# A change to a kernel

A Trainium2 kernel in raw Bass. Each change is traced through the code before it is run; then its result is given, and at the end why.

## The inputs

From the reference program:

~~~python
D_MODEL = 1024
BATCH = 1
SEQ = 256
DEPTH = 4
DEC_BATCH = 8
DEC_SEQ = 16
PAST_LEN = 128
CHUNK = 64
N_META = 16
N_MIXERS = 3
N_A = (DEPTH + N_MIXERS - 1) // N_MIXERS
N_B = (DEPTH + N_MIXERS - 2) // N_MIXERS
N_C = DEPTH // N_MIXERS
N_HEADS = 16
N_KV_HEADS = 4
HEAD_DIM = D_MODEL // N_HEADS
GROUP = N_HEADS // N_KV_HEADS
IDX_HEADS = 8
IDX_DIM = 64
TOP_K_MAX = 256
Q_BLOCK = 128
NEG_INF = -1e30
N_BUCKETS = 32
MAX_DISTANCE = 128
D_RNN = D_MODEL
LRU_BLOCKS = 4
LRU_BLOCK = D_RNN // LRU_BLOCKS
CONV_B = 4
LRU_C = 8.0
CONV_C = 3
D_FF = -(-8 * D_MODEL // (3 * 256)) * 256
RMS_EPS = 1e-6
kernel_name = "hybrid_dsa_rglru_shortconv_stream_step"
~~~

The reference program's inputs, by name, type and shape:

~~~text
x_prompt: float32 [1, 256, 1024]
x_sample: float32 [8, 16, 1024]
cache_k: float32 [2, 8, 128, 4, 64]
cache_v: float32 [2, 8, 128, 4, 64]
cache_kidx: float32 [2, 8, 128, 64]
state_h: float32 [1, 8, 1024]
state_conv_b: float32 [1, 8, 3, 1024]
state_conv_c: float32 [1, 8, 2, 1024]
meta_tokens: float32 [16, 1024]
rel_bias: float32 [32, 16]
norm_mix: float32 [4, 1024]
norm_ffn: float32 [4, 1024]
norm_final: float32 [1024]
a_wq: float32 [2, 1024, 1024]
a_wk: float32 [2, 1024, 256]
a_wv: float32 [2, 1024, 256]
a_wo: float32 [2, 1024, 1024]
a_wiq: float32 [2, 1024, 512]
a_wik: float32 [2, 1024, 64]
a_wiw: float32 [2, 1024, 8]
b_wy: float32 [1, 1024, 1024]
b_by: float32 [1, 1024]
b_wx: float32 [1, 1024, 1024]
b_bx: float32 [1, 1024]
b_conv_w: float32 [1, 4, 1024]
b_conv_b: float32 [1, 1024]
b_wr: float32 [1, 4, 256, 256]
b_br: float32 [1, 1024]
b_wi: float32 [1, 4, 256, 256]
b_bi: float32 [1, 1024]
b_lam: float32 [1, 1024]
b_wo: float32 [1, 1024, 1024]
b_bo: float32 [1, 1024]
c_win: float32 [1, 1024, 3072]
c_conv_w: float32 [1, 3, 1024]
c_wo: float32 [1, 1024, 1024]
f_wg: float32 [4, 1024, 2816]
f_wu: float32 [4, 1024, 2816]
f_wd: float32 [4, 2816, 1024]
~~~

## The kernel

This version passes the check below. Parts that the changes do not touch are left out, as marked.

~~~python
from contextlib import ExitStack
import numpy as np
import concourse.bass as bass
from concourse import mybir
F32 = mybir.dt.float32
F32R = mybir.dt.float32r
BF16 = mybir.dt.bfloat16
ALU = mybir.AluOpType
ACT = mybir.ActivationFunctionType
D = 1024
CH = D // 128
META, SEQ = 16, 256
# ... lines 13 to 27 left out
PAD_S = -TOPK_S % 8
ROUNDS_S = (TOPK_S + PAD_S) // 8
REL = NP_TOK - 1
RELW = REL + 128
TAKEN, INADM, DUMMY = -2.0 ** 127, -2.0 ** 126, 2.0 ** 126
MASKED = -1e30
RING = 4
AHEAD = 3
U_ATTN, U_REC, U_CONV, U_FFN = 25, 28, 32, 44 + 24
MIX = [U_ATTN, U_REC, U_CONV, U_ATTN]
UNIT0 = [sum(MIX[:l]) + l * U_FFN for l in range(DEPTH)]
NU = UNIT0[3] + MIX[3] + U_FFN
T_ATTN, T_REC, T_CONV, T_FFN = 33, 8 + 8 + 8, 24 + 8, 44 + 8
MIXT = [T_ATTN, T_REC, T_CONV, T_ATTN]
TILE0 = [sum(MIXT[:l]) + l * T_FFN for l in range(DEPTH)]
REC = [("x", 0), ("x", 1), ("x", 2), ("x", 3), ("x", 4), ("x", 5), ("g", 0), ("x", 6), ("x", 7), ("g", 1),
       ("y", 0), ("g", 2), ("y", 1), ("g", 3), ("y", 2), ("y", 3), ("y", 4), ("y", 5), ("y", 6), ("y", 7)]
# ... lines 45 to 51 stand in the diff
C_ID, C_DUP, C_D16, C_BSEL = 0, 128, 256, 272
NCONST = 280
BUCKET_FROM = [0, 1, 2, 3, 4, 5, 6, 7, 8, 12, 16, 23, 32, 46, 64, 91]
def bucket_runs():
    ends = BUCKET_FROM[1:] + [REL + 1]
    runs = []
    for b, (lo, hi) in enumerate(zip(BUCKET_FROM, ends)):
        runs.append((REL - hi + 1, hi - lo, b))
        if b and lo < 128:
            runs.append((REL + lo, min(hi, 128) - lo, 16 + b))
    return runs
XC_P, XC_S = 3 + NP_TOK, 3 + NQ
XCW = XC_P + NB * XC_S
CC_P, CC_S = 2 + NP_TOK, 2 + NQ
CCW = CC_P + NB * CC_S
LAYER_OF_A = [0, 3]
U_WO, U_WO_R = 17, 20
# ... lines 69 to 78 left out
GROUPS = [core_groups(a) for a in range(2)]
ITEMS = [[it for g in GROUPS[a] for it in g] for a in range(2)]
# ... lines 81 to 89 left out
def turn_uses(a):
    at, k = [], 0
    for its in GROUPS[a]:
        kind, _, what = its[0]
        for s in range(len(its)):
            if kind == "meta" or (kind == "prompt" and what[0]):
# ... lines 96 to 115 left out
def out_groups(a):
    og, k = [], 0
    for gp in range(2):
        for its in GROUPS[a]:
            kind, of, what = its[0]
            if of != gp:
                continue
            if kind == "prompt":
                og.append((k + what[0], what[2] == 2))
                k += 2 if what[0] and what[2] else 0
# ... lines 126 to 148 left out
def program(nc, w_all, x_t, params, consts, rel_t, st_b, st_h, st_c, ck_t, cki_t, cv,
            y_t, k_t, v_t, ki_t, h_o, cb_o, cc_o):
    ctx = ExitStack()
    with ctx:
# ... lines 153 to 171 left out
        def sem(name):
            return ctx.enter_context(nc.semaphore(name))
        x = sb("x", [128, CH, T])
        ra = cursor[0]
        a_hi, a_lo = sb("a_hi", [128, CH, T], F32R), sb("a_lo", [128, CH, T], F32R)
# ... lines 177 to 179 left out
        raw = sb("raw", [128, RING, 1024])
        w_hi, w_lo = sb("w_hi", [128, RING, 1024], F32R), sb("w_lo", [128, RING, 1024], F32R)
# ... lines 182 to 186 left out
        par = sb("par", [128, NPAR, CH])
# ... lines 188 to 214 left out
        R = Region(rh, hbytes)
# ... lines 216 to 229 left out
        R = Region(rb, buf_bytes)
# ... lines 231 to 244 left out
        R = Region(rtemp, 4 * T * 4)
# ... lines 246 to 252 left out
        R = Region(rh, hbytes)
        y_b = R.sb("y_b", [128, CH, T])
# ... lines 255 to 257 left out
        qq = R.sb("qq", [128, CH, T])
# ... lines 259 to 262 left out
        R = Region(rh, hbytes)
# ... lines 264 to 270 left out
        raw_in = [sem(f"raw_in{n}") for n in range(RING)]
        hi_ready = sem("hi_ready")
        lo_ready = sem("lo_ready")
# ... lines 274 to 285 left out
        in_x = [sem(f"in_x{n}") for n in range(CH // 2)]
        in_par, in_small, in_rel, in_cache = sem("in_par"), sem("in_small"), sem("in_rel"), sem("in_cache")
# ... lines 288 to 292 left out
        set_up = sem("set_up")
        consts_made = sem("consts_made")
        pool_set = sem("pool_set")
        rel_out = sem("rel_out")
        step = sem("step")
        y_out = sem("y_out")
        out_sem = sem("out_sem")
        aux_done = sem("aux_done")
        aux_ready = sem("aux_ready")
        sc_done = sem("sc_done")
        relu_done = sem("relu_done")
        summed = sem("summed")
        wsum_done = sem("wsum_done")
        masks = sem("masks")
        vt_done, vt_ready = sem("vt_done"), sem("vt_ready")
        lg_done, lg_ready = sem("lg_done"), sem("lg_ready")
        ex_done, pn_ready, biased_ready = sem("ex_done"), sem("pn_ready"), sem("biased_ready")
# ... lines 310 to 315 stand in the diff
        conv_ready, conv_hi = sem("conv_ready"), sem("conv_hi")
        gelu_ready, xb_ready = sem("gelu_ready"), sem("xb_ready")
        rows_set, tap_ready = sem("rows_set"), sem("tap_ready")
        xc_fed = sem("xc_fed")
        gate_out = sem("gate_out")
        th_ready, decays = sem("th_ready"), sem("decays")
        q_ready, sqrt_ready = sem("q_ready"), sem("sqrt_ready")
        h0_ready, xs_ready = sem("h0_ready"), sem("xs_ready")
        tail, yh_ready, hy_hi = sem("tail"), sem("yh_ready"), sem("hy_hi")
        hist = sem("hist")
        gated = sem("gated")
        gained = sem("gained")
        sq_in, part_sq = sem("sq_in"), sem("part_sq")
        last_sq = sem("last_sq")
        rows_out = sem("rows_out")
        y_ready = sem("y_ready")
        def width(item):
            kind, _, what = item
            return (KEYS_A, KEYS_B)[what[0]] if kind == "prompt" else KEYS_S if kind == "sample" else META
        def turned(item):
            kind, _, what = item
            if kind == "prompt":
                return [META, META + 128] if what[0] else [META]
# ... lines 339 to 345 left out
        def few_turned(a, g):
            kind, gp, what = GROUPS[a][g][0]
            t = pt[gp][buffer_of(a, g)]
            return t[:, 2, 384:512] if kind == "prompt" and what[0] else t[:, 1, 128:256]
# ... lines 350 to 355 left out
        def aff(i, k, c):
            return c if i is None else i * k + c
# ... lines 358 to 376 left out
        def out_views(a, g, dst):
            kind, gp, what = GROUPS[a][g][0]
# ... lines 379 to 381 left out
            if kind == "prompt":
                c = META + 128 * what[0]
                return [(ps[:, 0:512].rearrange("p (r q) -> p r q", r=4), dst[:, h, c:c + 128])]
            if kind == "sample":
                c = S0 + NQ * what
                return [(ps[rows[gi], :].rearrange("p (b1 b2 g r q) -> p g r b2 b1 q", b1=2, b2=2, g=2, r=4)[:, gi, :, b2],
                         dst[rows[gi], h, c:c + 64].rearrange("p r (b2 b1 q) -> p r b2 b1 q", b2=2, b1=2)[:, :, b2])
                        for gi in range(2) for b2 in range(2)]
            return [(ps[rows[gi], 64 * gi:64 * gi + 64].rearrange("p (r q) -> p r q", r=4), dst[rows[gi], h, 0:META])
                    for gi in range(2)]
        def backwards(v):
            n = v.shape[-1]
            return bass.AP(v.tensor, offset=v.offset + n - 1, ap=[list(v.ap[0]), [-1, n]])
        block = ctx.enter_context(nc.Block())
        @block.sync
        def _(sp):
            def load(i, u, k):
                s = u % RING
                if u >= RING:
# ... lines 401 to 406 stand in the diff
            for u in range(1, RING):
                load(None, u, 0)
            sp.dma_start(rel_sb[:], rel_t).then_inc(in_rel, 16)
            for dst, src in ((cst, consts), (stb, st_b), (sth, st_h), (stc, st_c)):
                sp.dma_start(dst[:], src).then_inc(in_small, 16)
            def stretch(u, end):
                loops = (end - u) // RING
                if loops:
                    with sp.Fori(0, loops) as i:
                        for j in range(RING):
                            load(i, u + j, RING)
                for v in range(u + loops * RING, end):
                    load(None, v, 0)
            def load_halves(w):
                for n in range(8):
                    u = w + n
                    sp.wait_ge(lo_ready, u - RING + 1)
                    m, c = w + 2 * (n % 4), 512 * (n // 4)
                    src = w_all[m:m + 2, :, c:c + 512].rearrange("o p n -> p o n")
                    sp.dma_start(raw[:, u % RING, :].rearrange("p (o n) -> p o n", o=2), src).then_inc(raw_in[u % RING], 16)
# ... lines 427 to 432 left out
            for m in (0, 4):
                sp.wait_ge(y_ready, m + 2)
                sp.dma_start(y_t[:, m:m + 2, :], yg[:, m:m + 2, META:T]).then_inc(y_out, 16)
            sp.wait_ge(y_out, 16 * 4)
        @block.gpsimd
        def _(pool):
# ... lines 439 to 460 left out
            def squares(n, m, tile):
                if tile is not None:
# ... lines 463 to 503 left out
            def recurrent(l):
# ... lines 505 to 508 left out
                pool.wait_ge(rows_set, 2)
                def tap(m):
                    pool.wait_ge(xb_ready, 2 * m + 2)
                    if m >= 2:
                        pool.wait_ge(conv_ready, m - 1)
                    n = XCW - 3
                    pool.tensor_scalar(cv1[:, m % 2, 0:n], xe[:, m, 0:n], par[:, P_CW, m:m + 1], par[:, P_CB, m:m + 1],
                                       ALU.mult, ALU.add).then_inc(tap_ready, 1)
                def restart(m):
                    pool.wait_ge(decays, 2 * m + 2)
                    first = a_r[:, m, S0:T].rearrange("p (b q) -> p b q", b=NB)[:, :, 0]
                    pool.tensor_tensor(h0a[:, m, :], first, sth[:, m, :], ALU.mult).then_inc(h0_ready, 1)
                    pool.wait_ge(h0_ready, 2 * m + 1)
                    pool.memset(first, 0.0).then_inc(h0_ready, 1)
                def scale(m):
                    pool.wait_ge(sqrt_ready, m + 1)
                    pool.tensor_tensor(xc[:, m, :], xc[:, m, :], qq[:, m, :], ALU.mult).then_inc(xs_ready, 1)
# ... lines 526 to 538 stand in the diff
                pool.dma_start(cb_o, hist_b[:]).then_inc(out_sem, 16)
                pool.dma_start(h_o, h_last).then_inc(out_sem, 16)
            zeros_of_scores()
            zeros_of_core()
            for v in few:
                pool.memset(v[:], 0.0).then_inc(pool_set, 1)
            pool.wait_ge(fed, CH)
            load_keys(0)
            pool.wait_ge(in_rel, 16)
            runs = bucket_runs()
            for c, n, b in runs:
                pool.tensor_copy(rel_row[:, RELW - c - n:RELW - c], rel_sb[:, b:b + 1].to_broadcast([16, n])).then_inc(pool_set, 1)
            pool.wait_ge(pool_set, 4 + len(runs))
            pool.dma_start(scratch, rel_row[:]).then_inc(rel_out, 16)
            pool.wait_ge(rel_out, 16)
            load_core(0)
            pool.wait_ge(ss_done, 1)
# ... lines 556 to 577 left out
                    pool.dma_start(v_t[a], v_f[:]).then_inc(out_sem, 16)
                    rows_of_core(a)
                if l == 1:
                    recurrent(l)
                if l == 2:
                    pool.wait_ge(conv_ready, 3 * CH)
                    pool.tensor_copy(hist_c[:], histories(ce, CC_P, CC_S, 2, 1 + NB)).then_inc(hist, 1)
                    pool.wait_ge(hist, 3)
                    pool.dma_start(cc_o, hist_c[:]).then_inc(out_sem, 16)
                for m in range(CH):
                    squares(2 * l + 1, m, TILE0[l] + MIXT[l] - CH + m)
                for m in range(CH - (l == DEPTH - 1)):
                    squares(2 * l + 2, m, TILE0[l] + MIXT[l] + 44 + m)
            n_out = OUTS[DEPTH - 1]
            pool.wait_ge(out_sem, 16 * n_out)
        @block.tensor
# ... lines 594 to 603 stand in the diff
                    pe.matmul(out, wh, hi[:, kc, c0:T], start=(first and n == 0), stop=False)
                    pe.matmul(out, wh, lo[:, kc, c0:T], start=False, stop=False)
                    mm = pe.matmul(out, wl, hi[:, kc, c0:T], start=False, stop=(last and n == len(blocks) - 1))
                    if done and n == len(blocks) - 1:
                        mm.then_inc(unit_used, 1)
                    elif half is not None and n == len(blocks) - 1:
                        mm.then_inc(half, 1)
                    if after is not None:
                        after(n)
            def bank_free(i, k, tile):
                if tile >= 4:
                    pe.wait_ge(evacuated, aff(i, k, tile - 3))
            full = [(b, b) for b in range(8)]
            def sum_squares(n):
                if n == 0:
                    pe.wait_ge(part_sq, CH - 1)
# ... lines 620 to 622 left out
            def project(l, u0, t0, n4, rhs, c0, fed_from, norm=None):
                if norm is not None:
# ... lines 625 to 634 left out
            def ffn(l):
                u0, t0 = UNIT0[l] + MIX[l], TILE0[l] + MIXT[l]
                project(l, u0, t0, 44 // 4, (a_hi, a_lo), C0[l], FED[l]["ffn"], 2 * l + 1)
# ... lines 638 to 645 left out
            def attention(l, a):
                u0, t0 = UNIT0[l], TILE0[l]
                inp = (a_hi, a_lo)
# ... lines 649 to 726 left out
                def dense(k, b):
                    u = u0 + 13 + k
                    if b == 0:
                        pe.wait_ge(lo_ready, u + 1)
# ... lines 731 to 741 left out
                    wh, wl = (w[:, u % RING, 128 * b:128 * b + 128] for w in (w_hi, w_lo))
# ... lines 743 to 764 left out
                def logits(n):
                    kind, gp, what = ITEMS[a][n]
                    keys = width(ITEMS[a][n])
                    if kind == "prompt":
                        if what[1] == 0:
# ... lines 770 to 772 left out
                    if kind == "sample":
                        b = what
# ... lines 775 to 801 left out
                def values(g):
                    kind, gp, what = GROUPS[a][g][0]
# ... lines 804 to 809 left out
                    if kind == "prompt":
                        col = 128 * what[2]
                        for i in range(2 if what[0] else 1):
# ... lines 813 to 822 left out
                    elif kind == "sample":
# ... lines 824 to 828 left out
                        mm = pe.matmul(ps[:], v_tok[:, 2 + what // 4, 128 * gp:128 * gp + 128], few_t[:], start=False, stop=True)
# ... lines 830 to 836 left out
                    for k, b in DENSE[a][n]:
                        dense(k, b)
                    if 0 <= n - LAG_TURN < N_IT[a]:
                        turn(n - LAG_TURN)
                    for g, e in enumerate(LAST[a]):
                        if e + LAG_PV == n:
                            values(g)
                pe.wait_ge(o_ready, OB[a] + N_OUT[a])
                pe.wait_ge(lg_ready, IB[a] + N_IT[a])
                for m in range(8):
                    j, u = 25 + m, u0 + 21 + m // 2
                    pe.wait_ge(evacuated, t0 + (j - 1 if m < 2 else j - 3))
                    unit(None, u, 0, [(4 * (m % 2) + b, 4 + b) for b in range(4)], (b_hi, b_lo), c0, bank[(t0 + j) % 4],
                         True, True, done=(m % 2 == 1), half=(first_done if m % 2 == 0 else None))
            def recurrent(l):
                u0, t0, f = UNIT0[l], TILE0[l], FED[l]
# ... lines 853 to 863 stand in the diff
                    tile = t0 + rec_unit(kind, m)[1]
                    bank_free(None, 0, tile)
                    unit(None, u0 + k, 0, full, (a_hi, a_lo), 0, bank[tile % 4], True, True, f["in"] if k == 0 else None)
                    if k == 0:
                        sum_squares(2 * l)
                for part in range(2):
                    for m in range(CH):
                        if part == 0 and m == 0:
                            pe.wait_ge(gate_out, 4 * 4)
                        if part == 0 and m >= 4:
                            pe.wait_ge(evacuated, t0 + 9 + m)
                        unit(None, u0 + 20 + 4 * part + m // 2, 0, [(4 * (m % 2) + b, 4 * part + b) for b in range(4)],
                             (b_hi, b_lo), 0, out_bank(t0, m), part == 0, part == 1, f["hy"] if m == 0 else None,
                             done=(m % 2 == 1), half=(first_done if part and m % 2 == 0 else None))
            def conv(l):
                u0, t0, f = UNIT0[l], TILE0[l], FED[l]
                project(l, u0, t0, 6, (a_hi, a_lo), 0, f["in"], 2 * l)
                project(l, u0 + 24, t0 + 24, 2, (b_hi, b_lo), 0, f["v"])
            pe.wait_ge(pool_set, 1)
            for _ in range(WARM_UP):
# ... lines 884 to 888 left out
            conv(2)
            ffn(2)
            attention(3, 1)
            ffn(3)
            pe.wait_ge(acc_ready, acc_count(8, CH - 1))
            for _ in range(TAIL_BUSY):
                pe.matmul(bank[7][:, 0:128], ones[:], ones[:], start=True, stop=True)
            pe.wait_ge(last_sq, 1)
            for c in range(3):
                for n, v in enumerate((sqsum, gate_s)):
                    mm = pe.matmul(bank[4][:, 8 * c:8 * c + 8], v[:, META + 128 * c:META + 128 * c + 128], ones[:, 0:8],
                                   start=(n == 0), stop=(n == 1))
            mm.then_inc(ss_done, 1)
            for _ in range(TAIL_BUSY):
                pe.matmul(bank[7][:, 0:128], ones[:], ones[:], start=True, stop=True)
            pe.wait_ge(last_sq, 2)
# ... lines 905 to 913 stand in the diff
                s = u % RING
                if u >= RING:
                    act.wait_ge(unit_used, aff(i, k, u - RING + 1))
                act.wait_ge(raw_in[s], aff(i, 4 * k, 16 * (u // RING + 1)))
                nc.scalar.activation(w_hi[:, s, :], raw[:, s, :], ACT.Copy).then_inc(hi_ready, 1)
            def normed(n, m, tile, dst, g):
                if tile is not None:
                    act.wait_ge(evacuated, tile + 1)
                nc.scalar.activation(dst[:, m, :], x[:, m, :], ACT.Copy, scale=par[:, g, m:m + 1]).then_inc(xhi, 1)
            tables = [-1]
            def table(func):
                tables[0] += 1
                nc.scalar.activation(warm[:, tables[0]:tables[0] + 1], ones[:, 0:1], func)
            def rms(n):
                if n == 0:
                    act.wait_ge(pool_set, 2)
                act.wait_ge(ss_done, n + 1)
                nc.scalar.activation(std[:], bank[4][:, 0:T], ACT.Sqrt, bias=eps_c[:], scale=1.0 / D).then_inc(std_ready, 1)
            def residual(l, u_end, tile, dst, g):
                table(ACT.Sqrt)
                for m in range(CH):
                    for u in range(u_end[m][0], u_end[m][1]):
                        split(None, 0, u + AHEAD)
                    if dst is not None:
                        normed(None, m, tile + m, dst, g)
                    elif g == P_NFIN:
                        act.wait_ge(evacuated, tile + m + 1)
                        nc.scalar.activation(yg[:, m, :], x[:, m, :], ACT.Copy, scale=par[:, g, m:m + 1]).then_inc(gained, 1)
            def residual_pairs(u, tile, dst, g):
                table(ACT.Sqrt)
                for m in range(0, CH, 2):
                    split(None, 0, u + m // 2 + AHEAD)
                    if m:
                        normed(None, m - 1, tile + m - 1, dst, g)
                    normed(None, m, tile + m, dst, g)
                normed(None, CH - 1, tile + CH - 1, dst, g)
            def ffn(l):
# ... lines 951 to 954 left out
                with act.Fori(0, FCH // 2) as i:
                    for j in range(2):
                        split(i, 4, u0 + 2 * j + AHEAD)
                        split(i, 4, u0 + 2 * j + 1 + AHEAD)
                        act.wait_ge(evacuated, aff(i, 4, t0 + 2 * j + 1))
                        nc.scalar.activation(silu_s[:, c0:T], gate_s[:, c0:T], ACT.Silu).then_inc(silu_ready, 1)
                        act.wait_ge(hid_ready, aff(i, 2, FCH * l + j + 1))
                        dst = h_hi[:, bass.ds(i * 2 + j, 1), c0:T].rearrange("p o t -> p (o t)")
                        nc.scalar.activation(dst, hid_s[:, c0:T], ACT.Copy).then_inc(hid_hi, 1)
                u0, t0 = u0 + 44, t0 + 44
                residual(l, [(u0 + 3 * m, u0 + 3 * m + 3) for m in range(CH)], t0,
                         a_hi if l < DEPTH - 1 else None, P_NMIX + l + 1 if l < DEPTH - 1 else P_NFIN)
            def attention(l, a):
                u0, t0 = UNIT0[l], TILE0[l]
                for j in range(5):
                    split(None, 0, u0 + j + AHEAD)
# ... lines 971 to 988 left out
                for j, (lo, hi) in zip((5, 6, 7, 8), ((0, 8), (8, 14), (14, 18), (18, 20))):
                    split(None, 0, u0 + j + AHEAD)
                    for r in range(lo, hi):
                        relu(r)
                for j in (9, 10, 11, 12):
                    split(None, 0, u0 + j + AHEAD)
# ... lines 995 to 1003 left out
                def copies(n):
                    k = USE[a][n][0]
                    kind, gp, what = ITEMS[a][n]
# ... lines 1007 to 1015 left out
                    if kind == "prompt" and what[0]:
                        nc.scalar.activation(p[:, 0:tiles, SLOT_COL[s]:SLOT_COL[s] + 128], src, ACT.Copy).then_inc(pt_copied, 1)
                    elif kind != "meta":
                        halves = p[:, 0:2, :].rearrange("p i (c q) -> p (i c) q", q=256)
                        nc.scalar.activation(halves[:, 0:tiles, 128 * (s // 2):128 * (s // 2) + 128], src, ACT.Copy).then_inc(pt_copied, 1)
                    else:
                        nc.scalar.activation(p[0:META, 0, 0:128], ps[0:META, 0:128], ACT.Copy).then_inc(pt_copied, 1)
                def values_of_meta():
                    act.wait_ge(vt_ready, a + 1)
                    for s in range(4):
                        ins = nc.scalar.activation(v_meta[:, s, :], bank[6][:, 0:256], ACT.Copy,
                                                   scale=cst[:, C_BSEL + 2 * s:C_BSEL + 2 * s + 1])
                    ins.then_inc(v_meta_ready, 1)
                def high(g):
# ... lines 1030 to 1032 left out
                    for src, dst in out_views(a, g, b_hi):
                        ins = nc.scalar.activation(dst, src, ACT.Copy)
                    ins.then_inc(o_hi, 1)
                start = [step_of(a, k, 0) for k in range(8)]
                for n in range(N_IT[a] + LAG_HI):
# ... lines 1038 to 1046 left out
                    for k in range(8):
                        if start[k] == n:
                            split(None, 0, u0 + 13 + k + AHEAD)
                residual_pairs(u0 + 21, t0 + 25, a_hi, P_NFFN + l)
            def recurrent(l):
                u0, t0 = UNIT0[l], TILE0[l]
                c4, nc4 = par2[:, 2, :], par2[:, 3, :]
                def gelu(m):
                    act.wait_ge(evacuated, t0 + rec_unit("y", m)[1] + 1)
                    nc.scalar.activation(y_b[:, m, :], y_b[:, m, :], ACT.Gelu_apprx_tanh, bias=par[:, P_BY, m:m + 1]).then_inc(gelu_ready, 1)
                def biased(m):
                    act.wait_ge(evacuated, t0 + rec_unit("x", m)[1] + 1)
                    for v in (xe[:, m, 3:XC_P], xe[:, m, XC_P:XCW].rearrange("p (b w) -> p b w", b=NB)[:, :, 3:XC_S]):
                        nc.scalar.activation(v, v, ACT.Identity, bias=par[:, P_BX, m:m + 1]).then_inc(xb_ready, 1)
                def high(m):
                    act.wait_ge(conv_ready, m + 1)
                    nc.scalar.activation(b_hi[:, m, :], xc[:, m, :], ACT.Copy).then_inc(conv_hi, 1)
                def gate(w):
                    act.wait_ge(unit_used, u0 + rec_unit("g", w)[0] + 1)
                    for half in range(2):
                        m = 2 * w + half
                        for g, dst in enumerate((a_r, ti)):
                            nc.scalar.activation(dst[:, m, :], bank[4 + 2 * half + g][:, 0:T], ACT.Tanh, bias=par2[:, g, m:m + 1],
                                                 scale=0.5).then_inc(gate_out, 1)
                    for m in (2 * w, 2 * w + 1):
                        act.wait_ge(gate_out, 2 * m + 1)
                        nc.scalar.activation(th[:, m, :], a_r[:, m, :], ACT.Tanh, bias=c4[:, m:m + 1],
                                             scale=c4[:, m:m + 1]).then_inc(th_ready, 1)
                def decay(m):
                    nc.scalar.activation(qq[:, m, :], a_r[:, m, :], ACT.Exp, bias=nc8[:, m:m + 1],
                                         scale=nc8[:, m:m + 1]).then_inc(decays, 1)
                    act.wait_ge(th_ready, m + 1)
                    act.wait_ge(decays, 2 * m + 1)
                    nc.scalar.activation(a_r[:, m, :], a_r[:, m, :], ACT.Exp, bias=nc4[:, m:m + 1],
                                         scale=nc4[:, m:m + 1]).then_inc(decays, 1)
                def root(m):
                    act.wait_ge(q_ready, m + 1)
                    nc.scalar.activation(qq[:, m, :], qq[:, m, :], ACT.Sqrt, scale=0.25).then_inc(sqrt_ready, 1)
                def merged_high(m):
                    act.wait_ge(yh_ready, m + 1)
                    nc.scalar.activation(b_hi[:, m, :], y_b[:, m, :], ACT.Copy).then_inc(hy_hi, 1)
                nc8 = par2[:, 4, :]
                behind = [[(biased, 0)], [(biased, 1)], [(biased, 2), (high, 0)], [(biased, 3), (high, 1)],
                          [(biased, 4), (high, 2)], [(biased, 5), (high, 3)], [(gate, 0), (high, 4)],
# ... lines 1091 to 1098 stand in the diff
                    if k == 0:
                        rms(2 * l)
                        table(ACT.Exp)
                    for what, m in behind[k]:
                        what(m)
                residual_pairs(u0 + 24, t0 + 16, a_hi, P_NFFN + l)
            def conv(l):
                u0, t0 = UNIT0[l], TILE0[l]
                rms(2 * l)
                for m in range(CH):
                    for j in range(3):
                        split(None, 0, u0 + 3 * m + j + AHEAD)
                    act.wait_ge(gated, m + 1)
                    nc.scalar.activation(b_hi[:, m, :], hid_s[:], ACT.Copy).then_inc(conv_hi, 1)
                residual(l, [(u0 + 24 + m, u0 + 25 + m) for m in range(CH)], t0 + 24, a_hi, P_NFFN + l)
# ... lines 1114 to 1121 stand in the diff
            for m in range(CH):
                if m % 4 == 0:
                    split(None, 0, 1 + m // 4)
                nc.scalar.activation(squared[m][:], x[:, m, :], ACT.Square).then_inc(sq_in, 1)
            attention(0, 0)
            ffn(0)
            recurrent(1)
            ffn(1)
            conv(2)
            ffn(2)
            attention(3, 1)
            ffn(3)
            act.wait_ge(ss_done, 9)
            nc.scalar.activation(fin[:, 0:3], bank[4][:, 0:24:8], ACT.Sqrt, bias=eps_c[:], scale=1.0 / D).then_inc(std_ready, 1)
            for m in (2, 6):
                act.wait_ge(y_ready, m + 2)
                act.dma_start(y_t[:, m:m + 2, :], yg[:, m:m + 2, META:T]).then_inc(y_out, 16)
        @block.vector
        def _(dve):
# ... lines 1141 to 1145 left out
            def split(i, k, u):
                if i is None and u >= NU:
                    return
                s = u % RING
                dve.wait_ge(hi_ready, aff(i, k, u + 1))
                nc.vector.tensor_tensor(w_lo[:, s, :], raw[:, s, :], w_hi[:, s, :].bitcast(F32), ALU.subtract).then_inc(lo_ready, 1)
            nhi = [0]
            def normed(m, src_hi, dst, g):
                nhi[0] += 1
                dve.wait_ge(xhi, nhi[0])
                nc.vector.scalar_tensor_tensor(out=dst[:, m, :], in0=x[:, m, :], scalar=par[:, g, m:m + 1],
                                               in1=src_hi[:, m, :].bitcast(F32), op0=ALU.mult, op1=ALU.subtract).then_inc(fed, 1)
# ... lines 1158 to 1161 left out
            def scaled(dst, ps, c0=0, rows=128, src=None):
                src = ps[0:rows, 0:T - c0] if src is None else src
                return nc.vector.tensor_tensor(dst, src, rstd[0:rows, c0:T], ALU.mult)
            def residual(l, u_end, tile, c0, dst, g):
                for m in range(CH):
                    lo, hi = u_end[m]
                    for u in range(lo, hi):
                        split(None, 0, u + AHEAD)
# ... lines 1170 to 1173 left out
                    if dst is not None:
                        normed(m, dst[0], dst[1], g)
            def residual_pairs(u, ps, c0, first, g, bias=None):
                for m in range(CH):
                    if m % 2 == 0:
                        split(None, 0, u + m // 2 + AHEAD)
# ... lines 1180 to 1183 left out
                    if bias is None:
# ... lines 1185 to 1188 left out
                    if m:
                        normed(m - 1, a_hi, a_lo, g)
                normed(CH - 1, a_hi, a_lo, g)
            def ffn(l):
                u0, t0, c0 = UNIT0[l] + MIX[l], TILE0[l] + MIXT[l], C0[l]
                rms(2 * l + 1)
                with dve.Fori(0, FCH // 2) as i:
                    for j in range(2):
                        split(i, 4, u0 + 2 * j + AHEAD)
                        split(i, 4, u0 + 2 * j + 1 + AHEAD)
                        dve.wait_ge(unit_used, aff(i, 4, u0 + 2 * j + 1))
                        scaled(gate_s[:, c0:T], bank[(t0 + 2 * j) % 4], c0).then_inc(evacuated, 1)
                        dve.wait_ge(unit_used, aff(i, 4, u0 + 2 * j + 2))
                        scaled(up_s[:, c0:T], bank[(t0 + 2 * j + 1) % 4], c0).then_inc(evacuated, 1)
                        dve.wait_ge(evacuated, aff(i, 4, t0 + 2 * j + 2))
                        dve.wait_ge(silu_ready, aff(i, 2, FCH * l + j + 1))
                        dve.wait_ge(fed, aff(i, 2, FED[l]["hid"] + j))
                        nc.vector.tensor_tensor(hid_s[:, c0:T], silu_s[:, c0:T], up_s[:, c0:T], ALU.mult).then_inc(hid_ready, 1)
                        dve.wait_ge(hid_hi, aff(i, 2, FCH * l + j + 1))
                        m = bass.ds(i * 2 + j, 1)
                        one = lambda h: h[:, m, c0:T].rearrange("p o t -> p (o t)")
                        nc.vector.tensor_tensor(one(h_lo), hid_s[:, c0:T], one(h_hi).bitcast(F32), ALU.subtract).then_inc(fed, 1)
                u0, t0 = u0 + 44, t0 + 44
                residual(l, [(u0 + 3 * m, u0 + 3 * m + 3) for m in range(CH)], t0, c0,
                         (a_hi, a_lo) if l < DEPTH - 1 else None, P_NMIX + l + 1)
            def attention(l, a):
# ... lines 1215 to 1218 left out
                def tile(j):
                    split(None, 0, u0 + j + AHEAD)
# ... lines 1221 to 1330 left out
                split(None, 0, u0 + 5 + AHEAD)
# ... lines 1332 to 1337 left out
                split(None, 0, u0 + 6 + AHEAD)
# ... lines 1339 to 1344 left out
                split(None, 0, u0 + 7 + AHEAD)
# ... lines 1346 to 1348 left out
                split(None, 0, u0 + 8 + AHEAD)
# ... lines 1350 to 1354 left out
                split(None, 0, u0 + 9 + AHEAD)
# ... lines 1356 to 1358 left out
                split(None, 0, u0 + 10 + AHEAD)
# ... lines 1360 to 1365 left out
                split(None, 0, u0 + 11 + AHEAD)
# ... lines 1367 to 1374 left out
                def reduced(n):
                    kind, gp, what = ITEMS[a][n]
# ... lines 1377 to 1381 left out
                    if kind == "prompt":
                        t, gi, r = what
# ... lines 1384 to 1392 left out
                def normalise(n):
                    kind, gp, what = ITEMS[a][n]
# ... lines 1395 to 1400 left out
                def low(g):
                    dve.wait_ge(o_hi, OB[a] + OUT[a][g][0] + 1)
                    for (src, dst), (_, hi) in zip(out_views(a, g, b_lo), out_views(a, g, b_hi)):
                        ins = nc.vector.tensor_tensor(dst, src, hi.bitcast(F32), ALU.subtract)
# ... lines 1405 to 1414 left out
                for n in range(N_IT[a] + LAG_LO):
# ... lines 1416 to 1434 left out
                    if n in OPENING:
                        split(None, 0, u0 + 12 + OPENING.index(n) + AHEAD)
                    for k in range(len(OPENING) - 1, 8):
                        if start[k] + 1 == n:
                            split(None, 0, u0 + 13 + k + AHEAD)
# ... lines 1440 to 1449 left out
            def recurrent(l):
                u0, t0 = UNIT0[l], TILE0[l]
                rows = lambda v: v.rearrange("p (b w) -> p b w", b=NB)
                def copy_out(k, kind, m):
# ... lines 1454 to 1457 left out
                    if kind == "y":
                        scaled(y_b[:, m, :], ps).then_inc(evacuated, 1)
# ... lines 1460 to 1463 left out
                def taps(m):
                    dve.wait_ge(tap_ready, m + 1)
                    n = XCW - 3
                    cw = lambda k: par[:, P_CW + k, m:m + 1]
# ... lines 1468 to 1475 left out
                def rest(m):
                    dve.wait_ge(th_ready, m + 1)
                    dve.wait_ge(decays, 2 * m + 1)
                    nc.vector.scalar_tensor_tensor(out=qq[:, m, :], in0=qq[:, m, :], scalar=1.0, in1=th[:, m, :],
                                                   op0=ALU.add, op1=ALU.mult).then_inc(q_ready, 1)
                def recur(m0):
                    pair = (m0, m0 + 1)
                    first = lambda m: rows(xc[:, m, S0:T])[:, :, 0]
                    for m in pair:
                        dve.wait_ge(xs_ready, m + 1)
                        nc.vector.scalar_tensor_tensor(out=xc[:, m, :], in0=ti[:, m, :], scalar=1.0, in1=xc[:, m, :],
                                                       op0=ALU.add, op1=ALU.mult).then_inc(tail, 1)
                    for n, m in enumerate(pair):
                        dve.wait_ge(h0_ready, 2 * m + 2)
                        dve.wait_ge(tail, 3 * m0 + 1 + n)
                        nc.vector.tensor_tensor(first(m), first(m), h0a[:, m, :], ALU.add).then_inc(tail, 1)
# ... lines 1492 to 1497 stand in the diff
                def low(m):
                    dve.wait_ge(conv_hi, m + 1)
                    nc.vector.tensor_tensor(b_lo[:, m, :], xc[:, m, :], b_hi[:, m, :].bitcast(F32), ALU.subtract).then_inc(xc_fed, 1)
                behind = [[], [(taps, 0)], [(taps, 1)], [(low, 0), (taps, 2)], [(low, 1), (taps, 3)], [(low, 2), (taps, 4)],
# ... lines 1502 to 1508 stand in the diff
                    if k == 0:
                        rms(2 * l)
                    if k < len(REC):
                        copy_out(k, *REC[k])
                    for what, c in behind[k]:
                        what(c)
                residual_pairs(u0 + 24, lambda m: out_bank(t0, m), 0, FIRST0[l], P_NFFN + l, par[:, P_BO, :])
            def conv(l):
                u0, t0 = UNIT0[l], TILE0[l]
                rms(2 * l)
                nc.vector.memset(ce[:, :, 0:2], 0.0)
                rows = lambda v: v.rearrange("p (b w) -> p b w", b=NB)
                for m in range(CH):
                    nc.vector.tensor_copy(rows(ce[:, m, CC_P:CCW])[:, :, 0:2], stc[:, m, :, :])
                for m in range(CH):
                    def taken(j, dst):
                        split(None, 0, u0 + 3 * m + j + AHEAD)
# ... lines 1526 to 1535 left out
                    cw = lambda k: par[:, P_CC + k, m:m + 1]
# ... lines 1537 to 1549 left out
                    nc.vector.tensor_tensor(b_lo[:, m, :], hid_s[:], b_hi[:, m, :].bitcast(F32), ALU.subtract).then_inc(fed, 1)
                residual(l, [(u0 + 24 + m, u0 + 25 + m) for m in range(CH)], t0 + 24, 0, (a_hi, a_lo), P_NFFN + l)
            def constants():
                dve.wait_ge(in_small, 64)
                lam = par[:, P_LAM, :]
# ... lines 1555 to 1557 left out
                nc.vector.tensor_scalar(par2[:, 0, :], par[:, P_BR, :], 0.5, None, ALU.mult)
                nc.vector.tensor_scalar(par2[:, 1, :], par[:, P_BI, :], 0.5, None, ALU.mult)
# ... lines 1560 to 1562 left out
                    bass.AP(cst[:].tensor, offset=cst[:, C_ID:C_ID + 128].offset,
                            ap=[list(cst[:].ap[0]), [NQ, NB], [0, 8], [1, NQ]])).then_inc(consts_made, 1)
            def softplus():
                s = lambda k: small[:, k, :]
                dve.wait_ge(set_up, 2)
                chain(nc.vector.tensor_scalar(s(3), s(2), 2.0, None, ALU.add))
                chain(nc.vector.reciprocal(s(3), s(3)))
                chain(nc.vector.tensor_tensor(s(4), s(2), s(3), ALU.mult))
                chain(nc.vector.tensor_tensor(s(5), s(4), s(4), ALU.mult))
                chain(nc.vector.tensor_scalar(s(6), s(5), 1.0 / 17, 1.0 / 15, ALU.mult, ALU.add))
                for k in (13, 11, 9, 7, 5, 3, 1):
                    chain(nc.vector.tensor_tensor(s(6), s(6), s(5), ALU.mult))
                    chain(nc.vector.tensor_scalar(s(6), s(6), 1.0 / k, None, ALU.add))
                chain(nc.vector.tensor_tensor(s(6), s(6), s(4), ALU.mult))
                chain(nc.vector.tensor_scalar(s(6), s(6), 8.0, None, ALU.mult))
                chain(nc.vector.tensor_scalar(s(7), s(0), 0.0, 4.0, ALU.max, ALU.mult))
                chain(nc.vector.tensor_tensor(par2[:, 2, :], s(6), s(7), ALU.add))
# ... lines 1580 to 1587 stand in the diff
            def added(m, k):
                nc.vector.tensor_tensor(squared[m][:], squared[m][:], squared[k][:], ALU.add).then_inc(part_sq, 1)
            split(None, 0, 1)
            for n, m in enumerate((0, 2, 4, 6)):
                if n == 2:
                    split(None, 0, 2)
                dve.wait_ge(sq_in, m + 2)
                added(m, m + 1)
            dve.wait_ge(part_sq, 4)
            added(0, 2)
            added(4, 6)
            dve.wait_ge(part_sq, 6)
            added(4, 0)
            attention(0, 0)
            softplus()
            ffn(0)
            recurrent(1)
# ... lines 1605 to 1651 left out
def kernel(**inputs):
# ... lines 1653 to 1663 left out
    params = np.concatenate([a["norm_mix"], a["norm_ffn"], a["norm_final"][None], a["b_by"], a["b_bx"], a["b_conv_w"][0],
                             a["b_conv_b"], a["b_br"], a["b_bi"], a["b_lam"], a["b_bo"], a["c_conv_w"][0]])
    n_a = a["cache_k"].shape[0]
    ins = {
        "w_all": _units(a),
        "x_t": _chunks(tokens).transpose(0, 2, 1),
        "params": _chunks(params),
# ... lines 1671 to 1702 left out
~~~

## The check

Each version is built for the chip and then run in the instruction-level simulator with its race detector on. The run must end, and the outputs must be finite and agree with the reference within bounds. A version can fail by a data race, a semaphore race, a deadlock, NaN or inf, wrong values, a read of memory that it has not written, or a refusal by the build. The simulator fills memory that was never written with NaN and refuses most reads of bytes that still belong to an earlier tile. The race detector takes semaphore waits and drains, with what follows from them, as order. Queue order serves between TensorE's matmuls and transposes, except in the row-tile case below; on another engine it does not order a compute instruction's write after an earlier compute instruction's read, whatever the distance. It also counts as data races, when nothing orders them, two engines on one PSUM bank and 32-partition quadrant, reads included; two matmuls from different row tiles of one tiling mode into one bank and quadrant; and two Pool instructions in which different Q7 cores both read or both write the same 16 partitions, the cores being counted from each operand's start partition. A wait on an engine's compute instruction covers its earlier compute instructions. Most reads of SBUF or PSUM bytes last written under another tensor's name are refused, padding included.

## Change 1, to the kernel above

~~~diff
--- before.py
+++ after.py
@@ -45,7 +45,7 @@
 def rec_unit(kind, m):
     k = REC.index((kind, m))
     return k, sum(1 for kd, _ in REC[:k] if kd != "g")
-WARM_UP, TAIL_BUSY = 24, 5
+WARM_UP, TAIL_BUSY = 17, 5
 (P_NMIX, P_NFFN, P_NFIN, P_BY, P_BX, P_CW, P_CB, P_BR, P_BI, P_LAM, P_BO, P_CC) = (
     0, 4, 8, 9, 10, 11, 15, 16, 17, 18, 19, 20)
 NPAR = 23
@@ -310,6 +310,7 @@
         tr_done = sem("tr_done")
         pt_copied = sem("pt_copied")
         pv_done = sem("pv_done")
+        first_hi, first_lo = sem("first_hi"), sem("first_lo")
         few_ready, v_spread, rinv_ready = sem("few_ready"), sem("v_spread"), sem("rinv_ready")
         few_spread, v_meta_ready = sem("few_spread"), sem("v_meta_ready")
         o_hi, o_ready = sem("o_hi"), sem("o_ready")
@@ -401,6 +402,7 @@
                     sp.wait_ge(lo_ready, aff(i, k, u - RING + 1))
                 src = w_all[u] if i is None else w_all[bass.ds(i * k + u, 1)].rearrange("o p n -> (o p) n")
                 sp.dma_start(raw[:, s, :], src).then_inc(raw_in[s], 16)
+            sp.dma_start(par[:], params).then_inc(in_par, 16)
             load(None, 0, 0)
             for n in (1, 3):
                 sp.dma_start(x[:, 2 * n:2 * n + 2, :], x_t[:, 2 * n:2 * n + 2, :]).then_inc(in_x[n], 16)
@@ -526,13 +528,14 @@
                 def merge(m):
                     pool.wait_ge(tail, 3 * m + (5, 3)[m % 2])
                     pool.wait_ge(gelu_ready, m + 1)
+                    pool.wait_ge(yh_ready, 4)
                     pool.tensor_tensor(y_b[:, m, :], y_b[:, m, :], qq[:, m, :], ALU.mult).then_inc(yh_ready, 1)
                 for what, m in [(tap, m) for m in range(7)] + [(restart, 0), (tap, 7), (restart, 1), (restart, 2), (restart, 3)] + [
                                 (scale, m) for m in range(4)]:
                     what(m)
                 pool.tensor_copy(hist_b[:], histories(xe, XC_P, XC_S, 3, 1 + NB)).then_inc(hist, 1)
                 for what in (restart, scale, merge):
-                    for m in range(0 if what is merge else 4, CH):
+                    for m in range(4, CH):
                         what(m)
                 pool.tensor_copy(h_last, qq[:, :, S0 - 1:T:NQ].rearrange("p c e -> p e c")).then_inc(hist, 1)
                 pool.wait_ge(hist, 2)
@@ -594,10 +597,15 @@
         def _(pe):
             def unit(i, u, k, blocks, rhs, c0, ps, first, last, fed_from=None, cols=128, done=True, half=None, after=None):
                 s = u % RING
-                pe.wait_ge(lo_ready, aff(i, k, u + 1))
+                if i is None and u == 0:
+                    pe.wait_ge(first_lo, 1)
+                else:
+                    pe.wait_ge(lo_ready, aff(i, k, u + 1))
                 hi, lo = rhs
                 out = ps[0:cols, 0:T - c0]
                 for n, (b, kc) in enumerate(blocks):
+                    if i is None and u == 0 and b == 4:
+                        pe.wait_ge(lo_ready, 1)
                     if fed_from is not None:
                         pe.wait_ge(fed, fed_from + kc + 1)
                     wh, wl = (w[:, s, b * 128:b * 128 + cols] for w in (w_hi, w_lo))
@@ -853,11 +861,11 @@
                 for k, (kind, m) in enumerate(REC):
                     if kind == "g":
                         pe.wait_ge(xc_fed, 2 * m + 2)
-                        if m:
-                            pe.wait_ge(gate_out, 4 * m)
-                        else:
+                        if not m:
                             pe.wait_ge(rstd_ready, 2 * l + 1)
                         for g in range(4):
+                            if m:
+                                pe.wait_ge(gate_out, 4 * m - 3 + g)
                             unit(None, u0 + k, 0, [(2 * g, 2 * m), (2 * g + 1, 2 * m + 1)], (b_hi, b_lo), 0, bank[4 + g],
                                  True, True, done=(g == 3))
                         continue
@@ -905,9 +913,9 @@
             pe.matmul(bank[5][:, 0:T - META], ones[:], up_s[:, 0:T - META], start=True, stop=True).then_inc(rows_out, 1)
         @block.scalar
         def _(act):
-            act.dma_start(par[:], params).then_inc(in_par, 16)
-            for n in (0, 2):
-                act.dma_start(x[:, 2 * n:2 * n + 2, :], x_t[:, 2 * n:2 * n + 2, :]).then_inc(in_x[n], 16)
+            for m in (0, 1):
+                act.dma_start(x[:, m, :], x_t[:, m, :]).then_inc(in_x[0], 16)
+            act.dma_start(x[:, 4:6, :], x_t[:, 4:6, :]).then_inc(in_x[2], 16)
             def split(i, k, u):
                 if i is None and u >= NU:
                     return
@@ -1091,8 +1099,8 @@
                           [(biased, 6), (high, 5), (decay, 0)], [(biased, 7), (decay, 1)], [(gate, 1), (high, 6)],
                           [(high, 7), (decay, 2), (decay, 3)], [(gate, 2)] + [(root, m) for m in range(4)], [(decay, 4), (decay, 5)],
                           [(gate, 3)], [(decay, 6), (decay, 7)], [(root, m) for m in range(4, 8)],
-                          [(gelu, m) for m in range(4)], [(gelu, 4), (merged_high, 0), (merged_high, 1)],
-                          [(merged_high, 2), (merged_high, 3), (gelu, 5)], [(gelu, 6)], [(gelu, 7), (merged_high, 4)],
+                          [(gelu, m) for m in range(4)], [(merged_high, m) for m in range(4)] + [(gelu, 4)],
+                          [(gelu, 5)], [(gelu, 6)], [(gelu, 7), (merged_high, 4)],
                           [(merged_high, 5), (merged_high, 6)], [(merged_high, 7)], []]
                 for k in range(len(REC) + 4):
                     split(None, 0, u0 + k + AHEAD)
@@ -1114,8 +1122,14 @@
             act.wait_ge(pool_set, 1)
             table(ACT.Sqrt)
             act.wait_ge(in_par, 16)
-            split(None, 0, 0)
-            for m in range(CH):
+            act.wait_ge(in_x[0], 16)
+            normed(None, 0, None, a_hi, P_NMIX)
+            act.wait_ge(raw_in[0], 16)
+            nc.scalar.activation(w_hi[:, 0, 0:512], raw[:, 0, 0:512], ACT.Copy).then_inc(first_hi, 1)
+            act.wait_ge(in_x[0], 32)
+            normed(None, 1, None, a_hi, P_NMIX)
+            nc.scalar.activation(w_hi[:, 0, 512:1024], raw[:, 0, 512:1024], ACT.Copy).then_inc(hi_ready, 1)
+            for m in range(2, CH):
                 if m % 2 == 0:
                     act.wait_ge(in_x[m // 2], 16)
                 normed(None, m, None, a_hi, P_NMIX)
@@ -1492,6 +1506,10 @@
                     for n, m in enumerate(pair):
                         dve.wait_ge(tail, 3 * m0 + 3 + n)
                         nc.vector.tensor_tensor_scan(qq[:, m, :], a_r[:, m, :], xc[:, m, :], 0.0, ALU.mult, ALU.add).then_inc(tail, 1)
+                def merge(m):
+                    dve.wait_ge(tail, 3 * m + (5, 3)[m % 2])
+                    dve.wait_ge(gelu_ready, m + 1)
+                    nc.vector.tensor_tensor(y_b[:, m, :], y_b[:, m, :], qq[:, m, :], ALU.mult).then_inc(yh_ready, 1)
                 def merged_low(m):
                     dve.wait_ge(hy_hi, m + 1)
                     nc.vector.tensor_tensor(b_lo[:, m, :], y_b[:, m, :], b_hi[:, m, :].bitcast(F32), ALU.subtract).then_inc(fed, 1)
@@ -1502,7 +1520,7 @@
                           [(low, 3), (taps, 5)], [(low, 4)], [(low, 5), (taps, 6), (rest, 0)], [(taps, 7), (rest, 1)],
                           [(low, 6), (rest, 2)], [(low, 7), (rest, 3)], [(recur, 0)],
                           [(recur, 2), (rest, 4), (rest, 5)], [], [(rest, 6), (rest, 7)],
-                          [], [(merged_low, 0), (merged_low, 1)], [(merged_low, 2), (merged_low, 3), (recur, 4)],
+                          [(merge, m) for m in range(4)], [(merged_low, m) for m in range(4)], [(recur, 4)],
                           [(recur, 6)], [], [(merged_low, 4), (merged_low, 5)], [(merged_low, 6), (merged_low, 7)], []]
                 for k in range(len(REC) + 4):
                     split(None, 0, u0 + k + AHEAD)
@@ -1580,8 +1598,16 @@
                 chain(nc.vector.tensor_scalar(par2[:, 3, :], par2[:, 2, :], -1.0, None, ALU.mult))
                 chain(nc.vector.tensor_scalar(par2[:, 4, :], par2[:, 2, :], -2.0, None, ALU.mult))
             dve.wait_ge(in_par, 16)
-            split(None, 0, 0)
-            for m in range(CH):
+            dve.wait_ge(in_x[0], 16)
+            normed(0, a_hi, a_lo, P_NMIX)
+            dve.wait_ge(first_hi, 1)
+            nc.vector.tensor_tensor(w_lo[:, 0, 0:512], raw[:, 0, 0:512], w_hi[:, 0, 0:512].bitcast(F32), ALU.subtract).then_inc(first_lo, 1)
+            dve.wait_ge(in_x[0], 32)
+            normed(1, a_hi, a_lo, P_NMIX)
+            dve.wait_ge(hi_ready, 1)
+            nc.vector.tensor_tensor(w_lo[:, 0, 512:1024], raw[:, 0, 512:1024], w_hi[:, 0, 512:1024].bitcast(F32),
+                                    ALU.subtract).then_inc(lo_ready, 1)
+            for m in range(2, CH):
                 if m % 2 == 0:
                     dve.wait_ge(in_x[m // 2], 16)
                 normed(m, a_hi, a_lo, P_NMIX)
~~~

### Trace

1. Hunks, in the diff's order.
 - `WARM_UP` 24 to 17: fewer warm-up matmuls.
 - New semaphores `first_hi`, `first_lo`.
 - SP now issues the `par` load (`in_par`), ahead of weight unit 0.
 - Pool `merge`: adds `wait_ge(yh_ready, 4)` and runs only for m = 4..7.
 - PE `unit`: unit 0 waits `first_lo`, then `lo_ready` at block 4.
 - PE gate units: one wait `gate_out >= 4*m` becomes four, `4*m - 3 + g`, for banks 4..7.
 - ACT loads: x chunks 0 and 1 become two DMAs, both on `in_x[0]`; chunks 4:6 stay on `in_x[2]`.
 - ACT `behind`: `merged_high` 0..3 move before `gelu` 4.
 - ACT opening: `normed` 0 and 1 interleave with the two halves of weight unit 0.
 - DVE: new `merge` for m = 0..3 and a moved `merged_low`; its opening is split like ACT's.

2. Warm-up and `par`. The warm-up count touches no data that a later reader takes. The `par` DMA still adds 16 to `in_par`; ACT and DVE both run `wait_ge(in_par, 16)` before the first `normed`, and `in_par` has one increment of 16 in the printed lines. Moving the queue does not alter that.

3. Weight unit 0, first half. Does PE read `w_hi` or `w_lo` too early? ACT writes `w_hi[:, 0, 0:512]` after `raw_in[0] >= 16` and increments `first_hi`. DVE waits `first_hi >= 1`, writes `w_lo[:, 0, 0:512]` and increments `first_lo`. PE waits `first_lo >= 1`. Blocks 0..3 use columns 0 to 511, so both writes are covered.

4. Weight unit 0, second half. ACT writes columns 512:1024 and sets `hi_ready` to 1; DVE waits that, writes `w_lo` and sets `lo_ready` to 1. PE waits `lo_ready >= 1` at b = 4, before columns 512 onward. Counts after that are unchanged: unit 1 gives 2. SP reloads slot 0 for u = 4 on `lo_ready >= 1`, which covers DVE's earlier first half and, through `first_hi` and `hi_ready`, both ACT reads of `raw`. Closed.

5. `xhi` and `fed` counts. ACT's `normed` order is 0, 1, 2..7, and DVE's is the same; `nhi` runs 1, 2, 3..8. `fed` still counts chunk by chunk, so PE's `fed_from + kc + 1` keeps its meaning. Chunks 2..7 wait `in_x[1]`, `in_x[2]`, `in_x[3]` at 16, each fed by one DMA.

6. `in_x[0]`. The lines are
 `for m in (0, 1): act.dma_start(x[:, m, :], x_t[:, m, :]).then_inc(in_x[0], 16)`,
 with no wait between the two. Then ACT and DVE each run `wait_ge(in_x[0], 16)` and read `x[:, 0, :]` in `normed(None, 0, ...)` and `normed(0, ...)`. Can the value 16 be reached with chunk 0 incomplete? Each transfer spans 128 partitions, and its 16 comes as separate increments from up to 16 engines. The Trainium skill's DMA page states that two DMAs in flight on one semaphore break this: a wait for the first's 16 can pass on early engine completions of the second, and completion is not FIFO per issuing engine. For example, 14 increments of chunk 0 plus 2 of chunk 1 make 16 while two engines' share of chunk 0 has not landed. Being issued from the same ACT queue gives no order.

7. Does another wait close it? `raw_in[0]` concerns weights, `in_par` the parameters; the `xhi` that DVE waits for follows ACT's own unprotected read. The next wait, `in_x[0] >= 32`, comes after these reads of chunk 0 and does not protect them. By contrast, `in_small` collects four DMAs but is waited at 64, the total. Here the intermediate value 16 is waited on, and either DMA's increments can satisfy it. The suspicion stands.

8. Gate banks. `gate(w)` issues for half 0: bank 4, bank 5; half 1: bank 6, bank 7, each adding 1 to `gate_out`. For m = 1, waits are 1, 2, 3, 4 for banks 4, 5, 6, 7; for m = 3 they are 9, 10, 11, 12. Each is the count after the reader of that bank in gate m-1. One engine increments, in order. The output pass still waits 16. Closed.

9. Merges of m = 0..3 on DVE. Waits on `tail` are 5, 6, 11, 12: scan of chunk 0 is the fifth, chunk 1 the sixth, chunk 2 the eleventh, chunk 3 the twelfth. `recur` 0 and 2 stand at entries 12 and 13, before entry 16. `gelu_ready >= m + 1` orders ACT's write of `y_b`. The inputs and output are SBUF F32 and legal on VectorE.

10. `yh_ready` has two writers. DVE gives 1..4, and Pool waits 4 before each of its own increments 5..8. ACT's `merged_high(m)` waits 1..8, so each threshold has one possible writer. Ordered.

11. Could the new order deadlock? ACT entry 16 runs `gelu` 0..3, needing y3 evacuated at DVE step 15. DVE step 16 copies y4 and then merges on `gelu_ready` up to 4. ACT entry 17 splits its unit first, then waits `yh_ready` up to 4; DVE has issued those merges in step 16. DVE step 17 needs `hi_ready` from ACT's entry 17 split and `hy_hi`, both issued by then. ACT's split needs unit k = 16 used, which PE reaches from earlier splits and evacuations, and its weights loaded, which SP does behind an earlier DVE split. No cycle.

12. Weighing. The unit-0 split, gate banks and merges all close. `in_x[0]` does not: the threshold 16 is met by increments of two unordered DMAs, at the very start of the run. It also implies a possible race on `x[:, 0, :]`, but the ambiguity lies in the wait itself, on every schedule, since nothing orders the second DMA's increments after the waits. A semaphore race is forecast.

Verdict before the run: it fails with a semaphore race (chance of passing: 12 in 100).

### Result

The version failed with a semaphore race.

~~~text
SemaphoreRace: Activation (I-7347) waits for semaphore $118 in_x0 >= 16, which can be met by Activation (I-7340) (incremented it to 16) and also by Activation (I-7341) (incremented it to 32): on hardware the wait may pass after either.
~~~

## Trying a fix

Step 6 found it: I-7340 and I-7341 are the ACT loads of x chunks 0 and 1, both on `in_x[0]` ($118), whose 16 is waited on while both may be in flight. Chunk 1 needs its own semaphore; the waits for 32 become waits for 16 on it.

~~~diff
--- before.py
+++ after.py
@@ -312,4 +312,5 @@
         pv_done = sem("pv_done")
         first_hi, first_lo = sem("first_hi"), sem("first_lo")
+        in_chunk1 = sem("in_chunk1")
         few_ready, v_spread, rinv_ready = sem("few_ready"), sem("v_spread"), sem("rinv_ready")
         few_spread, v_meta_ready = sem("few_spread"), sem("v_meta_ready")
@@ -914,6 +915,6 @@
         @block.scalar
         def _(act):
-            for m in (0, 1):
-                act.dma_start(x[:, m, :], x_t[:, m, :]).then_inc(in_x[0], 16)
+            for m, landed in ((0, in_x[0]), (1, in_chunk1)):
+                act.dma_start(x[:, m, :], x_t[:, m, :]).then_inc(landed, 16)
             act.dma_start(x[:, 4:6, :], x_t[:, 4:6, :]).then_inc(in_x[2], 16)
             def split(i, k, u):
@@ -1127,5 +1128,5 @@
             act.wait_ge(raw_in[0], 16)
             nc.scalar.activation(w_hi[:, 0, 0:512], raw[:, 0, 0:512], ACT.Copy).then_inc(first_hi, 1)
-            act.wait_ge(in_x[0], 32)
+            act.wait_ge(in_chunk1, 16)
             normed(None, 1, None, a_hi, P_NMIX)
             nc.scalar.activation(w_hi[:, 0, 512:1024], raw[:, 0, 512:1024], ACT.Copy).then_inc(hi_ready, 1)
@@ -1603,5 +1604,5 @@
             dve.wait_ge(first_hi, 1)
             nc.vector.tensor_tensor(w_lo[:, 0, 0:512], raw[:, 0, 0:512], w_hi[:, 0, 0:512].bitcast(F32), ALU.subtract).then_inc(first_lo, 1)
-            dve.wait_ge(in_x[0], 32)
+            dve.wait_ge(in_chunk1, 16)
             normed(1, a_hi, a_lo, P_NMIX)
             dve.wait_ge(hi_ready, 1)
~~~

Each of the two semaphores now takes one DMA and is waited on at its full 16 by ACT and DVE before the chunk is read, so neither load can satisfy the other's wait. One semaphore more should fit. The remaining risk is a fault that the first one hid, in the merges or gate banks, or a left-out wait on `in_x[0]`; the printed counts for both parts close, so a pass is likely. Chance of passing: 88 in 100.

The patched version passed the check.

The pass confirms that one semaphore for each of the two loads removes the race; the patched version was not run on a chip. The patch cures the fault: every wait on the two is now one DMA's full count. It gives up nothing of the change, since chunk 0 can still be read while chunk 1 is in flight, and costs one semaphore. The left-out wait on `in_x[0]` that the forecast allowed for was a guess.

## Why change 1 failed

The deciding rule is on the Trainium skill's DMA page: up to 16 engines each post a +1, so two DMAs in flight must not share a semaphore that is waited on below their total. A chip could therefore feed stale data into `a_hi`; the page reports such stale reads on trn2. Before the change `in_x[0]` counted one DMA over chunks 0:2, so 16 was its total.

The trace in hindsight. The forecast was right, and steps 6 and 7 decided it. The possible race on `x[:, 0, :]` in step 12 has the same cause, and the patched version lacks it, because `in_x[0]` now counts chunk 0 alone.

The pass of the patched version also bears out, for the simulator, what steps 3, 4 and 8 to 11 closed: the half-split unit 0, the gate-bank waits, the two writers of `yh_ready` and the new order. Step 11 leaned on DVE's `copy_out`, whose body is printed only in part.

To carry over. When one DMA is split into several so that a reader may start earlier, check whether a wait uses a count below the total of a semaphore that the pieces share. Such a wait is safe only if the increments it does not count are ordered after it, or after those that it counts, as when the later piece is issued only after the earlier one has been waited for. Pieces that may be in flight together and are waited for separately need a semaphore each, even when all are issued from one queue.
